# A change to a kernel

A Trainium2 kernel in raw Bass. Each change is traced through the code before it is run; then its result is given, and at the end why.

## The inputs

From the reference program:

~~~python
D_MODEL = 1024
BATCH = 1
SEQ = 512
DEPTH = 1
DEC_BATCH = 8
DEC_SEQ = 4
PAST_LEN = 2048
PAGE_SIZE = 128
CONV_W = D_MODEL // 2
CONV_K = 3
HEAD_DIM = 64
N_HEADS = (D_MODEL // 2) // HEAD_DIM
N_KV = 2
GROUP = N_HEADS // N_KV
ATT_W = N_HEADS * HEAD_DIM
KV_W = N_KV * HEAD_DIM
WINDOW = 128
Q_BLOCK = WINDOW
ATT_SCALE = HEAD_DIM ** -0.5
N_BRANCH = 2
IN_W = 3 * CONV_W + ATT_W + 2 * KV_W + N_BRANCH * D_MODEL
N_EXPERTS = 32
TOP_K = 4
D_FF = D_MODEL
SWIGLU_ALPHA = 1.702
SWIGLU_LIMIT = 7.0
MOE_BLOCK = 128
PLE_DIM = 256
RMS_EPS = 1e-5
kernel_name = "hybrid_gated_conv_swa_moe_step"
_drawn_inputs = setup_inputs
def setup_inputs(seed: int = 0) -> dict:
    key = jax.random.key(seed)
    ks = jax.random.split(key, 32)
    f32 = jnp.float32
    wb = min(WINDOW, PAST_LEN)
    nrm = lambda k, shape, s: jax.random.normal(k, shape, f32) * s
    gain = lambda k, shape: 1.0 + 0.01 * jax.random.normal(k, shape, f32)
    return {
        "x_prompt": nrm(ks[0], (BATCH, SEQ, D_MODEL), 1.0),
        "x_sample": nrm(ks[1], (DEC_BATCH, DEC_SEQ, D_MODEL), 1.0),
        "state_conv": nrm(ks[2], (DEPTH, DEC_BATCH, CONV_K - 1, CONV_W), 0.5),
        "cache_k": nrm(ks[3], (DEPTH, DEC_BATCH, wb, N_KV, HEAD_DIM), 1.0),
        "cache_v": nrm(ks[4], (DEPTH, DEC_BATCH, wb, N_KV, HEAD_DIM), 1.0),
        "p_prompt": nrm(ks[5], (DEPTH, BATCH, SEQ, PLE_DIM), 1.0),
        "p_sample": nrm(ks[6], (DEPTH, DEC_BATCH, DEC_SEQ, PLE_DIM), 1.0),
        "g_mix": gain(ks[7], (DEPTH, D_MODEL)),
        "w_in": nrm(ks[8], (DEPTH, D_MODEL, IN_W), D_MODEL ** -0.5),
        "conv_w": nrm(ks[9], (DEPTH, CONV_K, CONV_W), CONV_K ** -0.5),
        "sinks": nrm(ks[10], (DEPTH, N_HEADS), 0.5),
        "w_branch": nrm(ks[11], (DEPTH, N_BRANCH, CONV_W, D_MODEL), CONV_W ** -0.5),
        "w_out": nrm(ks[12], (DEPTH, D_MODEL, D_MODEL), D_MODEL ** -0.5),
        "g_ffn": gain(ks[13], (DEPTH, D_MODEL)),
        "w_router": nrm(ks[14], (DEPTH, D_MODEL, N_EXPERTS), D_MODEL ** -0.5),
        "b_router": nrm(ks[15], (DEPTH, N_EXPERTS), 0.01),
        "w_up": nrm(ks[16], (DEPTH, N_EXPERTS, D_MODEL, 2 * D_FF), D_MODEL ** -0.5),
        "b_up": nrm(ks[17], (DEPTH, N_EXPERTS, 2 * D_FF), 0.01),
        "w_down": nrm(ks[18], (DEPTH, N_EXPERTS, D_FF, D_MODEL), D_FF ** -0.5),
        "b_down": nrm(ks[19], (DEPTH, N_EXPERTS, D_MODEL), 0.01),
        "g_ple": gain(ks[20], (DEPTH, D_MODEL)),
        "w_ple_gate": nrm(ks[21], (DEPTH, D_MODEL, D_MODEL), D_MODEL ** -0.5),
        "w_ple": nrm(ks[22], (DEPTH, PLE_DIM, D_MODEL), PLE_DIM ** -0.5),
        "g_final": gain(ks[23], (D_MODEL,)),
    }
def setup_inputs(seed=0):
    import zlib
    import numpy as np
    out = dict(_drawn_inputs(seed))
    spreads = {}
    factors = {'b_up': 8.0, 'b_down': 8.0, 'g_ple': 200.0, 'g_final': 196.224}
    for name, (base, spread) in spreads.items():
        noise = np.random.default_rng([zlib.crc32(name.encode()), seed]).standard_normal(out[name].shape)
        drawn = base * np.exp(spread * noise) if base else spread * noise
        out[name] = __import__('jax').numpy.asarray(drawn.astype(out[name].dtype))
    for name, factor in factors.items():
        out[name] = (out[name] * factor).astype(out[name].dtype)
    return out
~~~

## The kernel

This version passes the check below. Parts that the changes do not touch are left out, as marked.

~~~python
import math
from contextlib import ExitStack
import numpy as np
import concourse.bass as bass
from concourse import mybir
F32 = mybir.dt.float32
F32R = mybir.dt.float32r
I32 = mybir.dt.int32
U32 = mybir.dt.uint32
ALU = mybir.AluOpType
ACT = mybir.ActivationFunctionType
AX_X = mybir.AxisListType.X
P = 128
# ... lines 14 to 18 left out
T = SEQ + TS
# ... lines 20 to 33 left out
NEXP, TOPK = 32, 4
# ... lines 35 to 40 left out
CH = 2048
# ... lines 42 to 61 left out
BLK = UPC + DNC
PEEL = 6
SMALL = (2, 3)
SCAP, SBANKS = 64, 2
SPIN = 3
STASH = 7
# ... lines 68 to 81 left out
def build(nc, A, O):
    with ExitStack() as ctx:
        def sem(name):
            return ctx.enter_context(nc.semaphore(name))
        SB0 = (nc.sbuf_base + 31) // 32 * 32
        nc.alloc_sbuf_tensor("slab", [P, 212800 // 4], F32)
        def at(name, shape, dt, off):
            n = int(np.prod(shape[1:])) * 4
            assert off + n <= 212800, (name, off + n)
            return nc.alloc_sbuf_tensor_at(name, shape, dt, offset=SB0 + off)
        CB = CH * 4
        raw2 = [at(f"raw_pair{q}", [P, 2 * CH], F32, 2 * q * CB) for q in range(BLK // 2)]
        raw = [raw2[s // 2][:, CH * (s % 2):CH * (s % 2) + CH] for s in range(BLK)]
        wh = [at(f"wh{s}", [P, CH], F32R, (4 + s if s < 2 else 10) * CB) for s in range(3)]
        wl = [at(f"wl{s}", [P, CH], F32R, (6 + s if s < 2 else 11) * CB) for s in range(3)]
        XA, XB = 8 * CB, 10 * CB
        R0 = 12 * CB
        R1 = R0 + 2 * KT * T * 4
        R2 = R1 + 2 * KT * T * 4
# ... lines 101 to 103 left out
        yTh = at("yTh", [P, 2 * CT, T], F32R, R1)
        yTl = at("yTl", [P, 2 * CT, T], F32R, R1 + KT * T * 4)
        xin = at("xin", [P, NT, D], F32, R1)
        brow = at("brow", [NEXP, 3 * D], F32, R1 + NT * D * 4)
# ... lines 108 to 116 left out
        strow = at("strow", [16, CW], F32, R1 + 32768)
# ... lines 118 to 126 left out
        qTl = at("qTl", [P, CT, SEQ], F32R, R1 + KT * T * 4)
        kTh = at("kTh", [P, SEQ], F32R, R1)
        kTl = at("kTl", [P, SEQ], F32R, R1 + T * 4)
        kvT = at("kvT", [P, 2, T], F32, off); off += (2 * T * 4 + 31) // 32 * 32
        vrow = at("vrow", [P, NT, P], F32, off); off += (NT * P * 4 + 31) // 32 * 32
        qbd = at("qbd", [P, NSEQ, 2 * NSEQ * 2], F32, off); off += (NSEQ * 32 * 4 + 31) // 32 * 32
        off = max(off, R2 + 2 * KT * T * 4)
        cst = at("cst", [P, CT, 18], F32, off); off += (CT * 18 * 4 + 31) // 32 * 32
        krow = at("krow", [P, 2, P], F32, off); off += (2 * P * 4 + 31) // 32 * 32
        assert off <= RC
        mTh = at("mTh", [P, KT, T], F32R, R2)
        mTl = at("mTl", [P, KT, T], F32R, R2 + KT * T * 4)
        sg = at("sg", [P, 2, 2, T], F32, XA)
        wo_h = [wh[1], wh[2], wh[0], at("wo_h3", [P, CH], F32R, 8 * CB)]
        wo_l = [wl[1], wl[2], wl[0], at("wo_l3", [P, CH], F32R, 9 * CB)]
        hrow = at("hrow", [P, NT, D], F32, R0)
        mrow = at("mrow", [P, 2, D], F32, R1)
        gffn = at("gffn", [P, D], F32, R1 + 20480)
        wr = at("wr", [P, KT, NEXP], F32, R1 + 24576)
        brt = at("brt", [P, NEXP], F32, R1 + 25600)
        hTf = at("hTf", [P, 2, KT * P], F32, R1 + 26112)
        gfc = at("gfc", [P, KT], F32, R1 + 34304)
        lgp = at("lgp", [P, 2, P], F32, R1 + 18432)
        mS = at("mS", [P, KT, TS], F32, R2 + 36128)
        gff4 = at("gff4", [P, QD], F32, R0 + 26848)
        off = R0 + 20480
        lg = at("lg", [P, NT, NEXP], F32, off); off += (NT * NEXP * 4 + 31) // 32 * 32
        top = at("top", [P, NT, 8], F32, off); off += (NT * 32 + 31) // 32 * 32
        topi = at("topi", [P, NT, 8], U32, off); off += (NT * 32 + 31) // 32 * 32
        topf = at("topf", [P, NT, TOPK], F32, off); off += (NT * 16 + 31) // 32 * 32
        ev = at("ev", [P, NT, TOPK], F32, off); off += (NT * 16 + 31) // 32 * 32
        esum = at("esum", [P, NT], F32, off); off += (32 + 31) // 32 * 32
        ersum = at("ersum", [P, NT], F32, off); off += (32 + 31) // 32 * 32
        oneh = at("oneh", [P, NT * TOPK, NEXP], F32, off); off += (NT * TOPK * NEXP * 4 + 31) // 32 * 32
        rk0 = at("rk0", [P, NT * TOPK], F32, off); off += (NT * TOPK * 4 + 31) // 32 * 32
        lap = at("lap", [P, NT * TOPK], F32, off); off += (NT * TOPK * 4 + 31) // 32 * 32
        key = at("key", [P, NT * TOPK], F32, off); off += (NT * TOPK * 4 + 31) // 32 * 32
        slot = at("slot", [P, NT * TOPK], F32, off); off += (NT * TOPK * 4 + 31) // 32 * 32
        mask = at("mask", [P, NT, NEXP], F32, off); off += (NT * NEXP * 4 + 31) // 32 * 32
        before = at("before", [P, NT, NEXP], F32, off); off += (NT * NEXP * 4 + 31) // 32 * 32
        all4 = at("all4", [P, 4, NEXP], F32, R2 + 12672)
        over = at("over", [P, 2], F32, off); off += (32 + 31) // 32 * 32
        pos = at("pos", [P, 2], F32, off); off += (32 + 31) // 32 * 32
        oh16 = at("oh16", [P, 2, MAXOVER], F32, R0 + 34304)
        ohk = at("ohk", [P, 2, MAXOVER], F32, R0 + 34048)
        kov = at("kov", [P, 2], F32, R0 + 34240)
        keyc = at("keyc", [P, 1], F32, off); off += 32
        place = at("place_of", [P, 1], F32, off); off += 32
        past = at("past", [P, 1], F32, off); off += 32
        smal = at("smal", [P, 1], F32, off); off += 32
        cnt2 = at("cnt2", [P, 1], F32, off); off += 32
        flag = at("flag", [P, NT * TOPK], F32, off); off += (NT * TOPK * 4 + 31) // 32 * 32
        flag0 = at("flag0", [P, NT * TOPK], F32, off); off += (NT * TOPK * 4 + 31) // 32 * 32
        tabE = at("tabE", [1, 64], I32, off); off += (256 + 31) // 32 * 32
        tabN = at("tabN", [1, 8], I32, off); off += (32 + 31) // 32 * 32
        assert off <= R0 + 26624
        ahead2 = at("ahead_pair", [P, 2 * CH], F32, R1 + 8192)
        ahead = [ahead2[:, 0:CH], ahead2[:, CH:], at("ahead_last", [P, CH], F32, R0 + 26624)]
# ... lines 185 to 190 stand in the diff
        acT2 = at("acT2", [P, 2 * SETS, P], F32, R0 + 8192)
        yrow = at("yrow", [P, D], F32, R0 + 12288)
        Bsel = at("Bsel", [P, NT * TOPK, NB], F32, R2)
        iota = at("iota", [P, P], F32, R2 + 4352)
        rank1 = at("rank1", [P, NT * TOPK, P], F32, R0)
        entry = at("entry", [P, NT * TOPK, 2, NB], F32, R0 + 10240)
        blk = at("blk", [P, NB], F32, R2 + 12416)
        padi = at("padi", [P, NB], F32, R2 + 4864)
        which = at("which", [P, NB], F32, R2 + 7168)
        plain = at("plain", [P, NB], F32, R2 + 7424)
        dstf = at("dstf", [P, NB], F32, R2 + 7680)
        turn = at("turn", [P, P], F32, R2 + 13312)
        bup = at("bup", [8, 512], F32R, R2 + 5120)
        bsel = at("bsel", [8, SETS, P], F32R, R2 + 35328)
        bself = at("bself", [8, SETS * P], F32, R1 + 16384)
        hot0 = at("hot0", [P, NT, P], F32, R2 + 7168)
        ent0 = at("ent0", [P, NT], F32, R2 + 9728)
        pad0 = at("pad0", [P, 1], F32, R2 + 9760)
        hot1 = at("hot1", [P, NT, P], F32, R2 + 9792)
        ent1 = at("ent1", [P, NT], F32, R2 + 12352)
        pad1 = at("pad1", [P, 1], F32, R2 + 12384)
        bd3 = at("bd3", [3 * NEXP, D], F32R, R2 + 13824)
        gpr = at("gpr", [P, NT * TOPK, NEXP], F32, R2)
        gsum = at("gsum", [P, NT, NEXP], F32, R2 + 2560)
        gs3 = at("gs3", [P, NT, 3 * NEXP], F32R, R2 + 7168)
        gT3 = at("gT3", [3 * NEXP, T], F32R, R0 + 30944)
        pp = at("pp", [P, NT, D], F32, R2 + 17920)
        pl_h = at("pl_h", [P, CH], F32R, R1 + 8192)
        pl_l = at("pl_l", [P, CH], F32R, 3 * CB)
        prow = at("prow", [P, NT, PLE], F32, 2 * CB)
        pTh = at("pTh", [P, 2, SEQ], F32R, R0 + 27872)
        pTl = [at("pTl0", [P, SEQ], F32R, R0 + 31968), at("pTl1", [P, SEQ], F32R, R2 + 37152)]
        pS = at("pS", [P, 2, TS], F32, R2 + 39424)
        hq = [at(f"hq{i}", [P, WF[i]], F32, R1 + (0, 4096, 24576, 28672, 32768)[i]) for i in range(NT)]
        nTh = at("nTh", [P, 2, KT, P], F32R, 0 * CB)
        nTl = at("nTl", [P, 2, KT, P], F32R, 1 * CB)
        yk = [at("yk0", [P, TOPK, D], F32, 10 * CB), at("yk1", [P, TOPK, D], F32, 2 * CB)]
        yk4 = at("yk4", [P, TOPK, QD], F32, R2)
        xnb = at("xnb", [P, 3, D], F32, R0)
        yl = at("yl", [P, D], F32R, R0 + 12288)
        yh = at("yh", [P, D], F32R, R0 + 16384)
        gfin = at("gfin", [P, D], F32, R0 + 20480)
        nS = at("nS", [P, KT, TS], F32, R0 + 24576)
        gpc = at("gpc", [P, KT], F32, R2 + 39648)
        sqj = at("sqj", [P, D], F32, R2 + 5120)
        idxf = at("idxf", [P, 1], F32, R2 + 10176)
        gate1 = at("gate1", [P, 1], F32, R2 + 10208)
        gate3 = at("gate3", [P, SETS], F32, R2 + 10144)
        Sel = at("Sel", [P, T], F32R, R2 + 10240)
        yn = at("yn", [P, LB], F32, R2 + 9120)
        gfi4 = at("gfi4", [P, QD], F32, R2 + 12800)
        gate_r = [at("gate_r0", [P, CH], F32, R1 + 16384), raw[4], raw[5], raw[8]]
        gate_l = [at(f"gate_l{g}", [P, CH], F32R, o) for g, o in enumerate((R1 + 16384, 4 * CB, 5 * CB, 8 * CB))]
        gate_h = [at(f"gate_h{g}", [P, CH], F32R, o) for g, o in enumerate((R1 + 8192, 6 * CB, 7 * CB, 9 * CB))]
        off = RC
        def small(name, shape, dt=F32):
# ... lines 247 to 286 left out
        bsel2f = at("bsel2f", [8, SBANKS, P], F32, R1 + 6144)
        bsel2 = at("bsel2", [8, SBANKS, P], F32R, R1 + 7168)
# ... lines 289 to 302 left out
        landed = [sem(f"landed{s}") for s in range(BLK)]
# ... lines 304 to 338 left out
        at_ed = sem("at_ed")
        at_pv = sem("at_pv")
        rows_mm = sem("rows_mm")
        rows_copied = sem("rows_copied")
        at_yh = sem("at_yh")
        at_yl = sem("at_yl")
        q_low = sem("q_low")
        k_high = sem("k_high")
        k_low = sem("k_low")
        kv_out = sem("kv_out")
        conv_out = sem("conv_out")
        sig_g = sem("sig_g")
        mg_step = sem("mg_step")
        mg_h = sem("mg_h")
        mg_l = sem("mg_l")
        xr_in = sem("xr_in")
        out_half = sem("out_half")
        half_added = sem("half_added")
        wo_ev = sem("wo_ev")
        r_in = sem("r_in")
        rc_in = sem("rc_in")
        m_done = sem("m_done")
        ms_done = sem("ms_done")
        folded = sem("folded")
        wr_done = sem("wr_done")
        mtr = sem("mtr")
        mtr_ev = sem("mtr_ev")
        lg_mm = sem("lg_mm")
        lg_part = sem("lg_part")
        lgp_ev = sem("lgp_ev")
        r_step = sem("r_step")
        r_exp = sem("r_exp")
        rk_mm = sem("rk_mm")
        order_mm = sem("order_mm")
        order_step = sem("order_step")
        tab_done = sem("tab_done")
        rows_out = [sem("rows_out_even"), sem("rows_out_odd")]
        pool_set = sem("pool_set")
        ent_done = sem("ent_done")
        rank_hot = sem("rank_hot")
        row0_step = sem("row0_step")
        row1_step = sem("row1_step")
        row_mm = sem("row_mm")
        hot_done = sem("hot_done")
        row_step = sem("row_step")
        io_in = sem("io_in")
        bup_in = sem("bup_in")
        bd_in = sem("bd_in")
        b_one = sem("b_one")
        gsum_done = sem("gsum_done")
        gs_hi = sem("gs_hi")
        gs_lo = sem("gs_lo")
        gs_tr = sem("gs_tr")
        gs_ev = sem("gs_ev")
        bd_mm = sem("bd_mm")
        h_add = sem("h_add")
        h_out = sem("h_out")
        gathered = sem("gathered")
        ahead_in = sem("ahead_in")
        xh_done = sem("xh_done")
        lin_done = sem("lin_done")
        silu_done = sem("silu_done")
        act_rows = sem("act_rows")
        ah_done = sem("ah_done")
        y_done = sem("y_done")
        y_side = sem("y_side")
        yn_done = sem("yn_done")
        scattered = sem("scattered")
        zeroed = sem("zeroed")
        y_in = sem("y_in")
        pair_sum = sem("pair_sum")
        y_add = sem("y_add")
        p_in = sem("p_in")
        ple_in = sem("ple_in")
        pl_hi = sem("pl_hi")
        pl_lo = sem("pl_lo")
        pick_in = sem("pick_in")
        picked = sem("picked")
        yh_done = sem("yh_done")
        yl_done = sem("yl_done")
        gf_in = sem("gf_in")
        gf4_in = sem("gf4_in")
        nlo_half = sem("nlo_half")
        nhi_half = sem("nhi_half")
        h_half = sem("h_half")
        pp_mm = sem("pp_mm")
        pp_ev = sem("pp_ev")
        ntr = sem("ntr")
        nhi = sem("nhi")
        nlo = sem("nlo")
        g_mm = sem("g_mm")
        g_sig = sem("g_sig")
        g_mul = sem("g_mul")
        sq_in = sem("sq_in")
        sq_out = sem("sq_out")
        msum = sem("msum")
        std_in = sem("std_in")
        std_out = sem("std_out")
        rinv_in = sem("rinv_in")
        rinv_out = sem("rinv_out")
        g_add = sem("g_add")
        o_done = sem("o_done")
        out_done = sem("out_done")
        block = ctx.enter_context(nc.Block())
        def mix_uses(c):
            return c // RAW_MIX + 1
        used = [7, 6, 6, 6] + [0] * 8
        lead = [1, 1, 1] + [0] * 9
        def small_block(i):
            return isinstance(i, int) and i in SMALL
        def banks_of(i):
            return SBANKS if small_block(i) else SETS
        def counts_for(i, b):
            return 2 if small_block(i) and b == SBANKS - 1 else 1
        @block.sync
        def _(sp):
            for i in range(NT):
                src = A["x_prompt"][0, P * i:P * i + P] if i < 4 else A["x_sample"].rearrange("n t d -> (n t) d")
# ... lines 457 to 460 left out
                if i == 2:
                    sp.dma_start(raw[0][:], A["w_mix"][0]).then_inc(landed[0], 16)
            for c in range(1, RAW_MIX):
                sp.dma_start(raw[c][:], A["w_mix"][c]).then_inc(landed[c], 16)
# ... lines 465 to 480 left out
            for c in range(RAW_MIX, NM):
                sp.wait_ge(split_done, c - RAW_MIX + 1)
                sp.dma_start(raw[c % RAW_MIX][:], A["w_mix"][c]).then_inc(landed[c % RAW_MIX], 16)
# ... lines 484 to 502 left out
                             A["x_sample"].rearrange("n t d -> (n t) d")[:, QD * j:QD * j + QD]).then_inc(xr_in, 16)
            sp.wait_ge(tiles_done, tiles_after(Z_CHUNKS + BR_CHUNKS - 1))
            sp.dma_start(gffn[:], A["g_ffn"].broadcast_to([P, D])).then_inc(r_in, 16)
            sp.dma_start(wr[:], A["w_router"][0].rearrange("(k p) e -> p k e", p=P)).then_inc(r_in, 16)
            sp.dma_start(brt[:], A["b_router"].broadcast_to([P, NEXP])).then_inc(r_in, 16)
            sp.dma_start(gfc[:], A["g_ffn_cols"]).then_inc(r_in, 16)
            for j in range(4):
                sp.dma_start(gff4[TS * j:TS * j + TS], A["g_ffn"][:, QD * j:QD * j + QD].broadcast_to([TS, QD])).then_inc(r_in, 16)
            sp.dma_start(fold[:], A["c_fold"]).then_inc(r_in, 16)
            for t, n in ((tri, "c_tri"), (ones, "c_ones"), (code, "c_code"), (io16, "c_io16"), (io32, "c_io32"),
                         (kbase, "c_kbase")):
                sp.dma_start(t[:], A[n]).then_inc(rc_in, 16)
            w_up, w_dn = A["w_up_pairs"], A["w_down_pairs"]
            def one(w, e, l):
                part = w[e, l // 2, :, CH * (l % 2):CH * (l % 2) + CH]
                return part if isinstance(e, int) else part.rearrange("e p n -> (e p) n")
            sp.wait_ge(split_done, 22)
            sp.dma_start(raw[1][:], one(w_up, 0, 1)).then_inc(landed[1], 16)
            sp.wait_ge(split_done, 23)
            sp.dma_start(prow[:, 0:4, :], A["p_prompt"][0, 0].rearrange("(i p) d -> p i d", p=P)).then_inc(p_in, 16)
            sp.dma_start(prow[0:TS, 4, :], A["p_sample"][0].rearrange("n t d -> (n t) d")).then_inc(p_in, 16)
            sp.wait_ge(split_done, 24)
            sp.dma_start(raw[3][:], A["w_ple_chunks"][0]).then_inc(ple_in, 16)
            sp.wait_ge(split_done, NM)
            sp.dma_start(raw[0][:], one(w_up, 0, 0)).then_inc(landed[0], 16)
            for n, i in enumerate(ORDER):
                if n == 0:
                    sp.wait_ge(tr_done, NT + 1)
                    sp.dma_start(raw[2][:], one(w_up, 0, 2)).then_inc(landed[2], 16)
                    sp.wait_ge(tiles_done, TB - NT + 1)
                    for m in (5, 7):
                        sp.dma_start(raw[m][:], one(w_up, 0, m)).then_inc(landed[m], 16)
                    for m in (10, 11):
                        sp.dma_start(raw[m][:], one(w_dn, 0, m - UPC)).then_inc(landed[m], 16)
                if n == NT - 1:
                    sp.wait_ge(tiles_done, TB)
                    sp.dma_start(iota[:], A["c_iota"]).then_inc(io_in, 16)
                    sp.dma_start(turn[:], A["c_turn"]).then_inc(io_in, 16)
                    sp.dma_start(bself[:], A["c_bsel"]).then_inc(io_in, 16)
                    for m in (4, 6):
                        sp.dma_start(raw[m][:], one(w_up, 0, m)).then_inc(landed[m], 16)
                rows = slice(P * i, P * i + ROWS[i])
                sp.wait_ge(wo_ev, n + 1)
                if i < NT - 1:
                    sp.dma_start(h_dram[rows], hrow[:, i, :]).then_inc(h_out, 16)
                else:
                    for j in range(4):
                        sp.dma_start(h_dram[rows, QD * j:QD * j + QD], hrow[TS * j:TS * j + TS, i, 0:QD]).then_inc(h_out, 16)
                sp.wait_ge(m_done, n + 1)
                if i < NT - 1:
                    sp.dma_start(m_dram[rows], mrow[:, n % 2, :]).then_inc(rows_out[n % 2], 16)
                else:
                    for j in range(4):
                        sp.dma_start(m_dram[rows, QD * j:QD * j + QD], mrow[TS * j:TS * j + TS, n % 2, 0:QD]).then_inc(rows_out[0], 16)
            sp.wait_ge(b_out, 32)
            for j in range(2):
# ... lines 559 to 573 stand in the diff
                return sp.value_load(tabE[0:1, bass.ds(i, 1)], min_val=0, max_val=NEXP - 1)
            def body(i, first):
                e_cur, e_prev = expert_of(i), expert_of(i - 1)
                sp.wait_ge(tiles_done, TB + 1 if first else TB + 12 * i - 15)
                for j in range(2):
                    sp.dma_start(bup[4 * j:4 * j + 4].bitcast(F32),
                                 bs_dram[bass.ds(e_cur, 1), j, 0:2 * FF].rearrange("e (q n) -> (e q) n", n=512)).then_inc(bup_in, 16)
                stash = isinstance(i, int) and i == STASH
                for q in range((UPC if first else BLK) // 2):
                    l = 2 * q
# ... lines 584 to 589 stand in the diff
                    if first:
                        src = w_up[1, q]
                    elif l < UPC:
                        src = w_up[bass.ds(e_cur, 1), q].rearrange("e p n -> (e p) n")
                    else:
                        src = w_dn[bass.ds(e_prev, 1), q - UPC // 2].rearrange("e p n -> (e p) n")
                    sp.dma_start(raw2[q][:], src).then_inc(landed[l], 16)
            body(1, True)
            body(2, False)
            end = sp.value_load(tabN[0:1, 0:1], min_val=NEXP, max_val=NEXP + MAXOVER)
            nb = sp.value_load(tabN[0:1, 1:2], min_val=NEXP - PEEL, max_val=NEXP + MAXOVER - PEEL) + PEEL
            for i in range(3, PEEL):
                body(i, False)
            with sp.Fori(PEEL, STASH) as i:
                body(i, False)
            body(STASH, False)
            body(STASH + 1, False)
            sp.dma_start(gpc[:], A["g_ple_cols"]).then_inc(gf_in, 16)
            sp.dma_start(gate_r[0][:], A["w_ple_chunks"][1]).then_inc(ple_in, 16)
            with sp.Fori(STASH + 2, end) as i:
                body(i, False)
            e_prev = sp.value_load(tabE[0:1, bass.ds(nb - 1, 1)], min_val=0, max_val=NEXP - 1)
            for l in range(DNC):
                sp.wait_ge(tiles_done, TB + 12 * nb - 16 + l + 1)
                sp.dma_start(raw[l][:], one(w_dn, bass.ds(e_prev, 1), l)).then_inc(landed[l], 16)
            sp.wait_ge(xh_done, nb)
            for g in range(3):
                sp.dma_start(bd3[NEXP * g:NEXP * g + NEXP].bitcast(F32), bs_dram[:, g % 2, 2 * FF:]).then_inc(bd_in, 16)
            sp.wait_ge(tiles_done, TB + 12 * nb - 11)
            sp.dma_start(gate_r[1][:], A["w_ple_chunks"][2]).then_inc(landed[4], 16)
            sp.wait_ge(tiles_done, TB + 12 * nb - 10)
            sp.dma_start(gate_r[2][:], A["w_ple_chunks"][3]).then_inc(landed[5], 16)
            y_parts = y_dram.rearrange("(k t) d -> t k d", k=TOPK)
            def tile_rows(i):
                rows = slice(P * i, P * i + P)
                sp.dma_start(hq[i][:], h_dram[rows]).then_inc(x_in[i], 16)
                sp.dma_start(yk[i % 2][:, 0:2, :], y_parts[rows, 0:2, :]).then_inc(x_in[i], 16)
                sp.dma_start(yk[i % 2][:, 2:4, :], y_parts[rows, 2:4, :]).then_inc(x_in[i] if i else y_in, 16)
            sp.wait_ge(scattered, 16 * nb - 16)
            tile_rows(0)
            sp.wait_ge(tiles_done, TB + 12 * nb - 7)
            sp.dma_start(gate_r[3][:], A["w_ple_chunks"][4]).then_inc(landed[8], 16)
            sp.wait_ge(tiles_done, TB + 12 * nb)
            tile_rows(1)
            g_final = A["g_final"].rearrange("(a d) -> a d", a=1)
            sp.wait_ge(gsum_done, 1)
            sp.dma_start(gfin[:], A["g_final_rows"]).then_inc(gf4_in, 16)
            sp.wait_ge(y_add, 8)
            tile_rows(2)
            for j in range(4):
                cols = slice(QD * j, QD * j + QD)
                sp.dma_start(gfi4[TS * j:TS * j + TS], g_final[:, cols].broadcast_to([TS, QD])).then_inc(gf4_in, 16)
            sp.wait_ge(y_add, 12)
            tile_rows(3)
            sp.wait_ge(gs_lo, 1)
            for j in range(4):
# ... lines 646 to 662 left out
        def _(pool):
# ... lines 664 to 684 left out
            pool.wait_ge(rows_out[1], 32)
            pool.wait_ge(rows_out[0], 96)
# ... lines 687 to 725 left out
        def _(act):
            def round_chunk(s, slot, land):
                act.wait_ge(landed[s], land)
                nc.scalar.activation(wh[slot][:], raw[s][:], ACT.Copy).then_inc(rounded, 1)
# ... lines 730 to 733 left out
            def round_wo(g):
# ... lines 735 to 737 left out
                elif g == 1:
                    act.wait_ge(conv_out, 32)
                elif g == 2:
# ... lines 741 to 743 left out
                act.wait_ge(landed[c % RAW_MIX], 16 * mix_uses(c))
                nc.scalar.activation(wo_h[g][:], raw[c % RAW_MIX][:], ACT.Copy).then_inc(rounded, 1)
# ... lines 746 to 776 left out
            def z_copy(n):
# ... lines 778 to 781 left out
                elif n < 6:
# ... lines 783 to 869 left out
            for dp in range(PAIRS):
# ... lines 871 to 887 left out
                for u in range(2):
# ... lines 889 to 896 left out
                    elif u == 0:
# ... lines 898 to 904 left out
            def moe_stat(i):
                w, n = WF[i], AT[i]
                act.wait_ge(wo_ev, n + 1)
                if n >= 2:
                    act.wait_ge(rows_out[n % 2], rows_before[n])
# ... lines 910 to 915 left out
            def m_copy(i, hf=0):
# ... lines 917 to 920 left out
                elif n > 2:
# ... lines 922 to 926 left out
                elif i < NT - 2:
# ... lines 928 to 937 left out
            nc.scalar.activation(pl_h[:], raw[3][:], ACT.Copy).then_inc(pl_hi, 1)
# ... lines 939 to 974 left out
            act.wait_ge(io_in, 48)
# ... lines 976 to 979 left out
            nc.scalar.activation(xT[:].rearrange("p (b k) n -> p b (k n)", b=2), ps[:, 6:8, 0:4 * CAP], ACT.Copy).then_inc(xh_done, 1)
            pp_copy(4)
            nc.scalar.activation(std[:, 7:8], epsb[:], ACT.Silu)
            act.wait_ge(rows_out[1], 32)
            act.wait_ge(rows_out[0], 96)
            silu(0, TB + 8)
            def body(i, first):
                if not first:
# ... lines 988 to 991 left out
            act.wait_ge(io_in, 64)
            nc.scalar.activation(bsel2[:], bsel2f[:], ACT.Copy).then_inc(b_rnd, 1)
# ... lines 994 to 1000 left out
            def round_ple(g):
# ... lines 1002 to 1004 left out
                else:
                    act.wait_ge(landed[(4, 5, 8)[g - 2]], (16 * nb + 16, 32, 16 * nb)[g - 2])
# ... lines 1007 to 1110 left out
        def _(dve):
            def split(cnt, s, slot):
                dve.wait_ge(rounded, cnt)
                nc.vector.tensor_tensor(wl[slot][:], raw[s][:], wh[slot][:].bitcast(F32), ALU.subtract)\
# ... lines 1115 to 1117 left out
            def split_wo(g):
                c = Z_CHUNKS + BR_CHUNKS + g
                dve.wait_ge(rounded, c + 1)
                nc.vector.tensor_tensor(wo_l[g][:], raw[c % RAW_MIX][:], wo_h[g][:].bitcast(F32), ALU.subtract)\
# ... lines 1122 to 1380 left out
            def route(i):
# ... lines 1382 to 1395 left out
                one = oneh[:, TOPK * i:TOPK * i + TOPK, :]
                nc.vector.tensor_tensor(one, io32[:].unsqueeze(1).broadcast_to([P, TOPK, NEXP]),
# ... lines 1398 to 1400 left out
                nc.vector.tensor_reduce(mask[0:r, i, :], one[0:r].rearrange("p k e -> p e k"), AX_X, ALU.add).then_inc(r_step, 1)
# ... lines 1402 to 1413 left out
            nc.vector.tensor_tensor(pl_l[:], raw[3][:], pl_h[:].bitcast(F32), ALU.subtract).then_inc(pl_lo, 1)
# ... lines 1415 to 1422 left out
            dve.wait_ge(io_in, 48)
# ... lines 1424 to 1633 left out
            def body(i, first):
                if not first:
# ... lines 1636 to 1640 left out
                turn_x(xT, i + 1, TB + 12 * i + 4)
# ... lines 1642 to 1795 left out
        def _(pe):
            mmul = nc.tensor.matmul
            def three(out, ah, al, bh, bl, first, last):
                mmul(out, ah, bh, start=first, stop=False)
# ... lines 1800 to 1860 left out
            def z_free(c):
                def wait(u):
# ... lines 1863 to 1865 left out
                    elif n < 10:
# ... lines 1867 to 1872 left out
            def scores(n):
# ... lines 1874 to 1881 left out
                for pair in ((2, 4), (3, 5), (0, 6), (1, 7)):
                    if pair[0] == 0 and n:
                        pe.wait_ge(at_yl, n)
                    for q, k, first, last in ((qTh, kTh, True, False), (qTh, kTl, False, False), (qTl, kTh, False, True)):
                        for h in pair:
                            half = slice(HD * (h // GRP), HD * (h // GRP) + HD)
                            ins = mmul(ps[:, 4 + h // 2, 256 * (h % 2) + lo:256 * (h % 2) + 256], q[half, h % GRP, tok],
                                       k[half, keys], start=first, stop=last)
# ... lines 1890 to 2175 left out
            def small_up(k, xT, w):
# ... lines 2177 to 2180 left out
                for b in range(SBANKS):
                    for j, g, q in small_groups(b):
                        ins = mmul(ps[32 * j:32 * j + 32, b, :], xT[:, k, 32 * g:32 * g + 32], w[:, 512 * q:512 * q + 512],
                                   start=False, stop=(k == UPC - 1))
                ins.then_inc(tiles_done, 1)
            def small_down(acT, c, slot):
                nk = 2 * SBANKS
                for k in (2 * c, 2 * c + 1):
                    for b in range(SBANKS):
                        for j, g, q in small_groups(b):
                            first = SCAP * (k // nk) + 32 * g
                            ins = mmul(ps[32 * j:32 * j + 32, 3 + b, 0:LB], acT[:, k % nk, first:first + 32],
                                       raw[slot][:, D * (k % 2) + LB * q:D * (k % 2) + LB * q + LB],
                                       start=(k == 0), stop=(k == KT - 1))
                ins.then_inc(tiles_done, 1)
            def up_chunk(k, xT, w):
                if k == 0:
                    for b in range(SETS):
                        mmul(ps[:, b, :], bsel[:, b, :], bup[:], start=True, stop=False)
                for b in range(SETS):
                    for j, g, q in groups(b):
                        ins = mmul(ps[32 * j:32 * j + 32, b, :], xT[:, k, 32 * g:32 * g + 32], w[:, 512 * q:512 * q + 512],
                                   start=False, stop=(k == UPC - 1))
                ins.then_inc(tiles_done, 1)
            def down_chunk(acT, c, slot, bank=3):
                for k in (2 * c, 2 * c + 1):
                    for b in range(SETS):
                        for j, g, q in groups(b):
                            side = 2 * SETS
                            a = acT[:, k, 32 * g:32 * g + 32] if k < side else acT[:, 2 * g + k - side, CAP:P]
                            ins = mmul(ps[32 * j:32 * j + 32, bank + b, 0:LB], a, raw[slot][:, D * (k % 2) + LB * q:D * (k % 2) + LB * q + LB],
                                       start=(k == 0), stop=(k == KT - 1))
                ins.then_inc(tiles_done, 1)
            pe.wait_ge(r_step, R0S + ROUT * NT + 9)
            for c in range(2):
                mmul(ps[0:1, 3, 0:MAXOVER], code[:, 0:1], oh16[:, c, :], start=(c == 0), stop=(c == 1))
            for c in range(2):
                mmul(ps[0:1, 3, 64:65], ones[:, 0:1], over[:, c:c + 1], start=(c == 0), stop=(c == 1))
            for c in range(2):
                ins = mmul(ps[:, 3, P:P + MAXOVER], ones[:], ohk[:, c, :], start=(c == 0), stop=(c == 1))
            ins.then_inc(rk_mm, 1)
            def slot_rows(tiles):
                for i in tiles:
                    r = ROWS[i]
                    pe.wait_ge(rank_hot, i + 1)
                    for k in range(TOPK):
                        n = TOPK * i + k
                        ins = mmul(ps[:, 4, 0:2 * NB], rank1[0:r, n, :], entry[0:r, n].rearrange("p c b -> p (c b)"),
                                   start=(n == 0), stop=(n == NT * TOPK - 1))
                if i == NT - 1:
                    ins.then_inc(row_mm, 1)
            project_ple(4)
            pe.wait_ge(gathered, 16)
            for k in range(KT):
                ins = nc.tensor.transpose(ps[:, 6 + k // 4, CAP * (k % 4):CAP * (k % 4) + CAP], xg[0:CAP, P * k:P * k + P],
                                          ident[0:CAP, 0:CAP])
            ins.then_inc(tr_done, 1)
            pe.wait_ge(pp_ev, 4)
            pe.wait_ge(tab_done, 1)
            pe.wait_ge(row1_step, 2)
            hold(8, ps[:, 3, 0:P])
            for k in range(UPC):
                pe.wait_ge(landed[k], 16 * used[k] + 16)
                if k == 0:
# ... lines 2245 to 2251 stand in the diff
            def body(i, first, late=False):
                stash = isinstance(i, int) and i == STASH
# ... lines 2254 to 2261 stand in the diff
                        pe.wait_ge(bup_in, 32 * i + 32)
                        pe.wait_ge(lin_done, SETS * i)
                        pe.wait_ge(xh_done, i + 1)
                    if small_block(i):
                        small_up(l, xT, raw[l])
                    else:
                        up_chunk(l, xT1 if first else xT, ahead[l] if stash and l < 3 else raw[l])
                pe.wait_ge(ah_done, i)
                if first:
                    pe.wait_ge(row_step, 11)
                else:
                    pe.wait_ge(y_done, i - 1)
                    pe.wait_ge(y_side, i - 1)
                for c in range(DNC):
                    if first or c % 2 == 0:
                        pe.wait_ge(landed[UPC + c], 16 * i)
                    if small_block(i - 1):
                        small_down(acT, c, UPC + c)
                    else:
                        down_chunk(acT, c, UPC + c)
            body(1, True)
            for i in range(2, PEEL):
                body(i, False)
            end = pe.value_load(tabN[0:1, 0:1], min_val=NEXP, max_val=NEXP + MAXOVER)
            nb = pe.value_load(tabN[0:1, 1:2], min_val=NEXP - PEEL, max_val=NEXP + MAXOVER - PEEL) + PEEL
            with pe.Fori(PEEL, STASH) as i:
                body(i, False)
            body(STASH, False)
            with pe.Fori(STASH + 1, end) as i:
                body(i, False, True)
            pe.wait_ge(lin_done, SETS * nb)
            pe.wait_ge(gs_lo, 1)
            for i in range(NT):
                r = ROWS[i]
                ins = nc.tensor.transpose(slot2(3)[0:3 * NEXP, P * i:P * i + r], gs3[0:r, i, :].bitcast(F32), ident[0:r, 0:r])
# ... lines 2297 to 2303 stand in the diff
                    pe.wait_ge(h_add, 1 if t == 2 else t)
                if t == NT - 1:
                    for j in range(4):
                        mmul(ps[TS * j:TS * j + TS, 6, 0:QD], gT3[:, SEQ:T].bitcast(F32),
                             bd3[:, QD * j:QD * j + QD].bitcast(F32), start=True, stop=False)
                    return
                for n in range(2):
                    mmul(ps[:, 2 * BIAS_SLOT[t] + n, :], gT3[:, P * t:P * t + P], bd3[:, 512 * n:512 * n + 512], start=True, stop=False)
            def last_rows(t):
                if t == NT - 1:
                    for y in (yh, yl):
                        for j in range(4):
                            ins = mmul(ps[TS * j:TS * j + TS, 6, 0:QD], Sel[0:CAP, SEQ:T].bitcast(F32),
                                       y[0:CAP, QD * j:QD * j + QD].bitcast(F32), start=False, stop=(y is yl))
                    ins.then_inc(bd_mm, 1)
                    return
                for n in range(2):
                    for y in (yh, yl):
                        if t == 0:
                            if n == 0 and y is yl:
                                pe.wait_ge(y_done, nb - 1)
                                pe.wait_ge(y_side, nb - 1)
                                for _ in range(FILL0):
                                    mmul(ps[:, 4, :], gT3[:, 0:P], bd3[:, 0:512], start=True, stop=True)
                            pe.wait_ge(yh_done if y is yh else yl_done, 2 * n + 1)
                        ins = mmul(ps[:, 2 * BIAS_SLOT[t] + n, :], Sel[0:CAP, P * t:P * t + P], y[0:CAP, 512 * n:512 * n + 512],
                                   start=False, stop=(y is yl))
                    if t == 0 and n == 0:
                        ins.then_inc(bd_mm, 1)
                ins.then_inc(bd_mm, 1)
            def n_turn(i):
                pe.wait_ge(h_add, i + 1)
                pe.wait_ge(nlo, i)
                for k in range(WF[i] // P):
                    if i == 1 and k == 4:
                        ins.then_inc(ntr, 1)
                    ins = nc.tensor.transpose(slot2(2)[:, P * k:P * k + P], hq[i][:, P * k:P * k + P], ident[:])
                ins.then_inc(ntr, 1)
                if i == 1:
                    for _ in range(FILL1):
                        mmul(ps[:, 2 * GATE_SLOT[1], :], gT3[:, 0:P], bd3[:, 0:512], start=True, stop=True)
            def n_turn_half(hf):
                pe.wait_ge(h_add if hf else h_half, 1)
                for k in range(4 * hf, 4 * hf + 4):
                    ins = nc.tensor.transpose(slot2(2)[:, P * k:P * k + P], hq[0][:, P * k:P * k + P], ident[:])
                ins.then_inc(ntr, 1)
            def gates_of(i):
                r = ROWS[i]
                if i == NT - 1:
                    pe.wait_ge(nhi, i + 1)
                    pe.wait_ge(g_sig, 2 * (i - 1))
                    for k in range(KT):
                        for part in (gate_h, gate_l):
                            for j in range(4):
                                w = part[2 * (k // KH) + j // 2][:].bitcast(F32).rearrange("p (k n) -> p k n", k=KH)
                                ins = mmul(ps[TS * j:TS * j + TS, 2 * GATE_SLOT[i], 0:QD], nS[:, k, :],
# ... lines 2360 to 2367 left out
                elif i:
# ... lines 2369 to 2416 left out
def kernel(**inputs):
# ... lines 2418 to 2428 left out
    def chunk(w, c):
        return w[:, c].reshape(KT, P, 256).transpose(1, 0, 2).reshape(P, CH)
# ... lines 2431 to 2434 left out
    def quarter(w, kh, ch):
        return w[512 * kh:512 * kh + 512, 512 * ch:512 * ch + 512].reshape(KH, P, 512).transpose(1, 0, 2).reshape(P, CH)
    mix += [quarter(w_out, kh, ch) for ch in range(2) for kh in range(2)]
    arrays["w_mix"] = np.ascontiguousarray(np.stack(mix))
    ple = [a["w_ple"][0].reshape(2, P, D).transpose(1, 0, 2).reshape(P, CH)]
    ple += [quarter(a["w_ple_gate"][0], kh, ch) for kh in range(2) for ch in range(2)]
    arrays["w_ple_chunks"] = np.ascontiguousarray(np.stack(ple))
    arrays["w_up_pairs"] = np.ascontiguousarray(
        a["w_up"][0].reshape(NEXP, UPC // 2, 2, P, CH).transpose(0, 1, 3, 2, 4).reshape(NEXP, UPC // 2, P, 2 * CH))
    arrays["w_down_pairs"] = np.ascontiguousarray(
        a["w_down"][0].reshape(NEXP, DNC // 2, 4, P, D).transpose(0, 1, 3, 2, 4).reshape(NEXP, DNC // 2, P, 2 * CH))
# ... lines 2446 to 2453 left out
    A = {n: nc.dram_tensor(n, v.shape, mybir.dt.from_np(v.dtype), kind="ExternalInput").ap() for n, v in arrays.items()}
# ... lines 2455 to 2458 left out
def constants():
# ... lines 2460 to 2491 left out
    out = {
# ... lines 2493 to 2497 left out
        "c_kbase": np.broadcast_to(base, (P, NEXP)), "c_bsel2": bsel2.reshape(8, SBANKS * P),
# ... lines 2499 to 2501 left out
~~~

## The check

Each version is built for the chip and then run in the instruction-level simulator with its race detector on. The run must end, and the outputs must be finite and agree with the reference within bounds. A version can fail by a data race, a semaphore race, a deadlock, NaN or inf, wrong values, a read of memory that it has not written, or a refusal by the build. The simulator fills memory that was never written with NaN and refuses most reads of bytes that still belong to an earlier tile.

## Change 1, to the kernel above

~~~diff
--- before.py
+++ after.py
@@ -185,6 +185,7 @@
         xT = at("xT", [P, KT, CAP], F32, R1 + 24576)
         xT1 = at("xT1", [P, KT, CAP], F32, R1 + 27648)
         xg = at("xg", [P, D], F32, R2 + 13824)
+        tmp3 = at("tmp3", [P, CH], F32, R1)
         gl = at("gl", [P, 2, SETS, LB], F32, R1)
         arow = at("arow", [P, SETS * LB], F32, R0)
         acT = at("acT", [P, 2 * SETS, P], F32, R0 + 4096)
@@ -559,15 +560,16 @@
                 sp.dma_start(bup[4 * j:4 * j + 4].bitcast(F32), bs_dram[0, j, 0:2 * FF].rearrange("(q n) -> q n", n=512)).then_inc(bup_in, 16)
             for c in (0, 1):
                 sp.dma_start(raw[UPC + c][:], one(w_dn, 0, c)).then_inc(landed[UPC + c], 16)
+            sp.wait_ge(rows_out[0], 96)
+            sp.wait_ge(rows_out[1], 32)
+            sp.dma_start(tmp3[:], one(w_up, 0, 3)).then_inc(landed[3], 16)
             sp.wait_ge(pp_mm, NT)
-            sp.dma_start(raw[3][:], one(w_up, 0, 3)).then_inc(landed[3], 16)
+            sp.dma_start(raw[3][:], one(w_up, 1, 3)).then_inc(landed[3], 16)
             sp.wait_ge(b_rnd, 2)
             sp.wait_ge(tab_done, 1)
             e_ahead = sp.value_load(tabE[0:1, STASH:STASH + 1], min_val=0, max_val=NEXP - 1)
             sp.dma_start(ahead2[:], w_up[bass.ds(e_ahead, 1), 0].rearrange("e p n -> (e p) n")).then_inc(ahead_in, 16)
             sp.dma_start(ahead[2][:], one(w_up, bass.ds(e_ahead, 1), 2)).then_inc(ahead_in, 16)
-            sp.wait_ge(rows_out[1], 32)
-            sp.dma_start(bsel2f[:].rearrange("r b m -> r (b m)"), A["c_bsel2"]).then_inc(io_in, 16)
             def expert_of(i):
                 if isinstance(i, int) and i < 2:
                     return i
@@ -584,6 +586,10 @@
                     if stash and q == 0:
                         continue
                     sp.wait_ge(tiles_done, TB + l + 2 if first else TB + 12 * i - 16 + l + 2)
+                    if first and q == 1:
+                        sp.dma_start(raw[2][:], one(w_up, 1, 2)).then_inc(landed[2], 16)
+                        sp.dma_start(bsel2f[:].rearrange("r b m -> r (b m)"), A["c_bsel2"]).then_inc(io_in, 16)
+                        continue
                     if stash and q == 1:
                         sp.dma_start(raw[3][:], one(w_up, bass.ds(e_cur, 1), 3)).then_inc(landed[3], 16)
                         continue
@@ -2245,7 +2251,7 @@
                     pe.wait_ge(b_rnd, 2)
                     pe.wait_ge(bup_in, 32)
                     pe.wait_ge(xh_done, 1)
-                up_chunk(k, xT, raw[k])
+                up_chunk(k, xT, tmp3 if k == 3 else raw[k])
             pe.wait_ge(pp_ev, NT)
             pe.wait_ge(ent_done, 1)
             slot_rows(range(NT))
@@ -2254,8 +2260,8 @@
                 for l in range(UPC):
                     if stash and l < 3:
                         pe.wait_ge(ahead_in, 32)
-                    elif stash and l == 3:
-                        pe.wait_ge(landed[3], 16 * used[3] + 32)
+                    elif l == 3 and (first or stash):
+                        pe.wait_ge(landed[3], 16 * used[3] + (32 if first else 48))
                     elif l % 2 == 0:
                         pe.wait_ge(landed[l], 16 * (used[l] - (lead[l] if late else 0)) + 16 * i + 16)
                     if l == 0:
@@ -2297,7 +2303,7 @@
             ins.then_inc(gs_tr, 1)
             pe.wait_ge(ah_done, nb)
             for c in range(DNC):
-                pe.wait_ge(landed[c], 16 * used[c] + (32, 48)[c // 2] if c % 2 else 16 * (used[c] - lead[c]) + 16 * nb + 16)
+                pe.wait_ge(landed[c], 16 * used[c] + (32, 64)[c // 2] if c % 2 else 16 * (used[c] - lead[c]) + 16 * nb + 16)
                 down_chunk(acT2, c, c, 0)
             def bias_rows(t):
                 if t >= 2:
~~~

### Trace

1. Hunks in the diff's order.
 - Hunk 1: new SBUF tensor `tmp3`, [P, CH] F32 at R1, 8192 bytes per partition.
 - Hunk 2 (SP): waits on `rows_out[0]` 96 and `rows_out[1]` 32 move up. Expert 0's chunk 3 goes to `tmp3` and increments `landed[3]`. After `pp_mm` NT, `raw[3]` takes expert 1's chunk 3, also on `landed[3]`. The old `rows_out[1]` wait and the `bsel2f` load leave this place.
 - Hunk 3 (SP `body`): for `first` and q == 1, only `raw[2]` is loaded (`landed[2]`), then `bsel2f` (`io_in`).
 - Hunk 4 (PE): expert 0, k == 3, reads `tmp3`.
 - Hunk 5 (PE): the l == 3 wait is 16*used[3]+32 for `first` and +48 for the stash block.
 - Hunk 6 (PE): the final down wait for c == 3 rises from +48 to +64.

2. Space and neighbours of `tmp3`. It spans R1 to R1+8192. `mrow` ([P, 2, 1024] F32) is the same range. `ahead2` and `pl_h` begin at R1+8192, so they do not overlap. `xT` at R1+24576 runs to `xT1` at R1+27648, so CAP = 96 and three groups of four column quarters fill SETS = 3 banks. With LB = 256, `gl` is 2*3*256*4 = 6144 bytes, R1 to R1+6144. `bsel2f` is R1+6144 to R1+7168, and `bsel2` is R1+7168 to R1+8192. All three lie inside `tmp3`. It is placed over existing bytes, so no slab growth follows.

3. Is `mrow` free when `tmp3` is written? The row stores increment `rows_out[0]` at n = 2 and 4 by 16 each, and the last tile increments it by 4*16: 32+64 = 96. `rows_out[1]` gets n = 1 and 3: 32. Both new waits therefore ask for the full counts, and every store out of `mrow` has completed. The writers of `mrow` precede `m_done`, on which those stores wait. Whether PE also reads `mrow` for a transpose is in omitted lines; nothing is concluded there. SP itself issued the awaited stores earlier, so these waits cannot block in a cycle.

4. Do `gl`, `bsel2f` or `bsel2` overwrite `tmp3` before PE reads it? `silu(0, TB + 8)` names a count after all eight up chunks of expert 0, and the chunk that reads `tmp3` is the fourth. The `bsel2f` load now follows `sp.wait_ge(tiles_done, TB + l + 2 ...)` with l = 2, hence TB+4. PE increments `tiles_done` once per chunk, on the last matmul, so TB+4 is reached after k = 3 has read `tmp3`. `bsel2` follows `act.wait_ge(io_in, 64)`, which needs that load. That count cannot be met by an early fourth load against the 48 waits either: SP passed `b_rnd` 2 and `tab_done` before reaching the body. The overlays close on TB+4.

5. Does splitting pair 1 in `body(1, True)` lose a fill? `raw[2]` was last read by expert 0's k = 2 (TB+3), so a write after TB+4 is safe. `landed[2]` goes from 96 to 112 for expert 0 and to 128 here; PE for i = 1, l = 2 waits for 16*6+16+16 = 128. `raw[3]` is filled separately with `one(w_up, 1, 3)`, which selects pair 1's second half of expert 1. Its old contents, `pl_l` at 3*CB, serve `project_ple`, and the wait `pp_mm` NT precedes the write. Expert 0 no longer reads `raw[3]`, so an early write of expert 1 there spoils no operand.

6. Counts on `landed[3]`. The weight mix leaves 16*6 = 96. `tmp3` brings 112, expert 1's `raw[3]` 128, the stash load 144 and the tail load 160. PE asks for 16*6+16 = 112 at expert 0, 96+32 = 128 at i = 1, 96+48 = 144 at the stash and 96+64 = 160 at the tail. For blocks such as i = 2 the pair increments `landed[2]` only, and l = 3 has no wait of its own. All totals agree.

7. Totals alone do not identify a DMA. Can the second load's increments satisfy the wait for the first? The lines on SP are:
 `sp.dma_start(tmp3[:], one(w_up, 0, 3)).then_inc(landed[3], 16)`
 `sp.wait_ge(pp_mm, NT)`
 `sp.dma_start(raw[3][:], one(w_up, 1, 3)).then_inc(landed[3], 16)`
 The only wait between them is on `pp_mm`, which the PLE projection increments. SP does not wait for `tmp3` to land.

8. Does `pp_mm` depend indirectly on `tmp3` having landed? In PE's order, `project_ple(4)` precedes the `gathered` wait, the transposes of `xg` and the loop `for k in range(UPC): pe.wait_ge(landed[k], 16 * used[k] + 16)`. The first PE wait for `tmp3` is at k = 3 in that loop, after the last projection. The `ahead` loads come after the second DMA. Thus the second DMA may be issued with the first still in flight, and PE may still be before its wait for 112.

9. Values in that case: `landed[3]` stands at 96 with two DMAs outstanding, each adding 16. The wait for 112 needs any 16 increments. The Trainium skill's DMA page states that a DMA's participating engines finish independently, that completion is not FIFO per issuing engine, and that two in-flight DMAs sharing a semaphore can meet the earlier wait before the earlier data has landed. Both loads span 128 partitions on SP, so k = 16. For example, 10 increments from `tmp3` and 6 from `raw[3]` give 112 while six engines' shares of `tmp3` are still missing. Issue order on one queue does not close this.

10. Contrast with the code before. The old `raw[3]` load for expert 0 was alone on `landed[3]` until `body(1)` reached its later pair fill, and that fill increments `landed[2]`. Other `landed` reuses, such as the mix loads after `split_done` and the block fills after `tiles_done`, come after the consumer passed its wait on the earlier fill. The new `raw[3]` load has no such gate: TB+4 would follow the k = 3 wait, but `pp_mm` NT precedes it. The wait for 128 at i = 1 is sound, since it takes both full counts; only the 112 wait is ambiguous.

11. Remaining operands. `tmp3` is F32 in SBUF with the same shape as `raw[k]`, and `up_chunk` slices it identically, so the matmul operand and its PSUM banks do not change legality. Progress also holds: `tmp3` is issued before SP waits for `pp_mm`, and expert 0 can run to TB+4 without `bsel2f`, so the moved load makes no visible cycle.

12. Weighing: slot overlays, final counts and the split of pair 1 close. The fault met first is expert 0's `landed[3]` wait at 112, which increments of two unordered DMAs can meet. Reading `tmp3` too early would be its consequence. The ambiguity exists in the order of the code even if a schedule lets the first load finish long before the second. The forecast is a semaphore race on `landed[3]`; some doubt remains over whether the detector treats loads from one queue as ordered.

Verdict before the run: it fails with a semaphore race (chance of passing: 22 in 100).

### Result

The version failed with a semaphore race.

~~~text
SemaphoreRace: PE (I-6422) waits for semaphore $103 landed3 >= 112, which can be met by SP (I-430) (incremented it to 112) and also by SP (I-432) (incremented it to 128): on hardware the wait may pass after either.
~~~

## Trying a fix

Trace steps 7 to 9 found this fault: I-430 is the `tmp3` load (`landed3` to 112), I-432 the `raw[3]` load (to 128), and I-6422 PE's wait for 112 at k = 3. The second load's increments must be ordered after the first's, and a wait on SP supplies that.

~~~diff
--- before.py
+++ after.py
@@ -565,4 +565,5 @@
             sp.dma_start(tmp3[:], one(w_up, 0, 3)).then_inc(landed[3], 16)
             sp.wait_ge(pp_mm, NT)
+            sp.wait_ge(landed[3], 16 * used[3] + 16)
             sp.dma_start(raw[3][:], one(w_up, 1, 3)).then_inc(landed[3], 16)
             sp.wait_ge(b_rnd, 2)
~~~

`used[3]` is 6, so SP holds the second load until `landed[3]` is 112, when only the `tmp3` load can have raised it. Its increments then follow all those that PE's wait counts. No total changes, so 128, 144 and 160 stand. The new wait needs only a DMA already issued and closes no cycle. What remains is a fault hidden behind this one, such as a left-out reader of `mrow` or a left-out `io_in` wait. Chance of passing: 87 in 100.

The patched version passed the check.

The pass confirms that the added wait on SP cures the fault: the second load's increments now come after all those that PE's wait counts. The try's "must" was too strict: the second load's increments would also be safe if they were ordered after PE's wait for 112. The patched version was not run on a chip. The change keeps `tmp3` and the moved `bsel2f` load. Given up is the overlap of the two loads, and SP's later `ahead` loads also wait until `tmp3` has landed.

## Why change 1 failed

The rule for DMA increments on one semaphore: an increment that a wait did not count is safe only when it is ordered after that wait or after the increments that the wait counted. The Trainium skill's DMA page gives the reason: engines finish independently, so two loads in flight on one semaphore can fill an early count. A chip could therefore read part of `tmp3` before it lands.

Before the change the `raw[3]` load was alone on its semaphore at that count, since the next pair fill increments `landed[2]`.

The trace in hindsight. The forecast was right. Steps 7 to 9 decided it, and they hold. Step 1 is wrong in one detail: only the wait on `rows_out[1]` moves up, while the wait on `rows_out[0]` is new. Step 3 left PE reads of `mrow` to omitted lines; step 4's order for `silu` leans on its printed argument `TB + 8`, its body being left out. The result settles step 12's doubt for this wait: the checker does not take the increments of these two loads from one queue as ordered. The patched version keeps the `tmp3` overlay, the moved `bsel2f` load and every count of step 6, so the simulator did not object to those; that settles nothing about a chip.

To carry over. When a change adds a second DMA to a semaphore on which a wait asks for the first one's count alone, check that the wait between the two DMAs implies that the first has landed in full or that the consumer has passed its wait for it. If not, let the consumer's wait take the full counts of both loads, wait for the first load's full count before issuing the second, issue the second only after the consumer has passed its wait, or give the first load its own semaphore and lower every later count.
